# A change to a kernel

A Trainium2 kernel in Tile for eight cores. Each change is traced through the code before it is run; then its result is given, and at the end why.

## The inputs

From the reference program:

~~~python
D_MODEL = 1024
BATCH = 1
SEQ = 512
DEPTH = 1
GRID_W = 64
CTX_LEN = 256
HEAD_DIM = 64
NA_WIDTH = D_MODEL // 2
NA_HEADS = NA_WIDTH // HEAD_DIM
NA_ROWS = 8
NA_COLS = 16
CONV_CH = D_MODEL // 4
CONV_K = 3
FOURIER_WIDTH = D_MODEL - NA_WIDTH - CONV_CH
FOURIER_GROUPS = 4
FOURIER_GROUP_DIM = FOURIER_WIDTH // FOURIER_GROUPS
IN_WIDTH = 3 * NA_WIDTH + 3 * CONV_CH + FOURIER_WIDTH
N_EXPERTS = 16
CAPACITY_FACTOR = 2
EXPERT_HIDDEN = 256 * (-(-8 * D_MODEL // (3 * 256)))
N_MOD = 6
RMS_EPS = 1e-6
NEG_INF = -1e30
kernel_name = 'hybrid_na_conv_fourier_ec_block'
_drawn_inputs = setup_float32
def setup_float32(seed: int = 0) -> dict:
    key = jax.random.key(0)
    ks = jax.random.split(key, 20)
    d = D_MODEL
    nrm = lambda k, shape, s: jax.random.normal(k, shape, jnp.float32) * s
    return {
        'x': nrm(ks[0], (BATCH, SEQ, d), 1.0),
        'c': nrm(ks[1], (BATCH, d), 1.0),
        'ctx': nrm(ks[2], (BATCH, CTX_LEN, d), 1.0),
        'c_ctx': nrm(ks[3], (d,), 1.0),
        'w_mod': nrm(ks[4], (DEPTH, d, N_MOD * d), 0.5 * d ** -0.5),
        'b_mod': nrm(ks[5], (DEPTH, N_MOD * d), 0.02),
        'g_pre_mix': 1.0 + nrm(ks[6], (DEPTH, d), 0.05),
        'g_post_mix': 1.0 + nrm(ks[7], (DEPTH, d), 0.05),
        'g_pre_ffn': 1.0 + nrm(ks[8], (DEPTH, d), 0.05),
        'g_post_ffn': 1.0 + nrm(ks[9], (DEPTH, d), 0.05),
        'w_in': nrm(ks[10], (DEPTH, d, IN_WIDTH), d ** -0.5),
        'rpb': nrm(ks[11], (DEPTH, NA_HEADS, 2 * NA_ROWS - 1, 2 * NA_COLS - 1), 0.1),
        'conv_w': nrm(ks[12], (DEPTH, CONV_K, CONV_CH), CONV_K ** -0.5),
        'g_mix_out': 1.0 + nrm(ks[13], (DEPTH, d), 0.05),
        'w_out': nrm(ks[14], (DEPTH, d, d), d ** -0.5),
        'w_router': nrm(ks[15], (DEPTH, d, N_EXPERTS), d ** -0.5),
        'w_gate': nrm(ks[16], (DEPTH, N_EXPERTS, d, EXPERT_HIDDEN), d ** -0.5),
        'w_up': nrm(ks[17], (DEPTH, N_EXPERTS, d, EXPERT_HIDDEN), d ** -0.5),
        'w_down': nrm(ks[18], (DEPTH, N_EXPERTS, EXPERT_HIDDEN, d), EXPERT_HIDDEN ** -0.5),
    }
def setup_float32(seed=0):
    import zlib
    import numpy as np
    out = dict(_drawn_inputs(seed))
    spreads = {}
    factors = {'g_post_ffn': 3.803, 'rpb': 2.994}
    for name, (base, spread) in spreads.items():
        noise = np.random.default_rng([zlib.crc32(name.encode()), seed]).standard_normal(out[name].shape)
        drawn = base * np.exp(spread * noise) if base else spread * noise
        out[name] = jnp.asarray(drawn.astype(out[name].dtype))
    for name, factor in factors.items():
        out[name] = (out[name] * factor).astype(out[name].dtype)
    return out
def setup_inputs():
    return {k: jnp.asarray(v).astype(jnp.bfloat16) for k, v in setup_float32(0).items()}
~~~

## The kernel

This version passes the check below. Parts that the changes do not touch are left out, as marked.

~~~python
import numpy as np
import concourse.bass as bass
from concourse import mybir
BF = mybir.dt.bfloat16
F32 = mybir.dt.float32
ALU = mybir.AluOpType
ACTF = mybir.ActivationFunctionType
AX = mybir.AxisListType
EPS = 1e-6
TINY = 1e-37
def input_shard_spec():
    a = ("core_a", "core_b", "hbm")
# ... lines 13 to 20 left out
def _constants():
    p = np.arange(128)
    t2, ul, ur = np.meshgrid(np.arange(4), np.arange(16), np.arange(8), indexing="ij")
# ... lines 24 to 32 left out
    cl = p // 8
# ... lines 34 to 47 left out
def kernel(tc, ins, outs):
    import ml_dtypes
    nc = tc.nc
    V, A, T, G, SP = nc.vector, nc.scalar, nc.tensor, nc.gpsimd, nc.sync
# ... lines 52 to 58 left out
    def bc(ap, shape):
        return ap.to_broadcast(shape)
    from contextlib import ExitStack
    es = ExitStack()
    with es:
        ARENA = 54 * 1024
        NS = 37
        RING = es.enter_context(tc.sbuf_pool(name="ring", bufs=1))
        AR = es.enter_context(tc.sbuf_pool(name="arena", bufs=1))
        PS = es.enter_context(tc.psum_pool(name="ps", bufs=1))
        placed = {False: [], True: []}
        def al(name, shape, dt, a, b, top=False):
            size = int(np.prod(shape[1:])) * (4 if dt == F32 else 2)
            size = -(-size // 32) * 32
            off = 0
            for o, s in sorted((o, s) for o, s, pa, pb in placed[top] if not (pb < a or b < pa)):
                if o - off >= size:
                    break
                off = max(off, o + s)
            assert off + size <= (NS * 4096 if top else ARENA), (name, off + size)
            placed[top].append((off, size, a, b))
            if top:
                return RING.tile(list(shape), dt, name=name, tag=name, offset=NS * 4096 - off - size)
            return AR.tile(list(shape), dt, name=name, tag=name, offset=off)
# ... lines 83 to 88 stand in the diff
        gmat = al("gmat", [128, 128], F32, 0, 6)
        epsc = al("epsc", [128, 1], F32, 0, END)
        dmy = al("dmy", [128, 1], F32, 0, END)
        io64 = al("io64", [64, 64], F32, 0, END)
# ... lines 93 to 104 stand in the diff
        vstB = al("vstB", [35, 128], BF, 0, 3)
# ... lines 106 to 110 left out
        xr = al("xr", [128, 6, 1024], BF, 0, 2, top=True)
        w = al("w", [128, 8, 352], BF, 0, 2, top=True)
        cfs = al("cfs", [128, 1024], F32, 0, 4)
        dfts = al("dfts", [64, 64], F32, 0, 4)
        wrb = al("wrb", [128, 8, 16], BF, 0, 4)
# ... lines 116 to 128 stand in the diff
        for g in range(3):
            SP.dma_start(out=w[:, :, 64 * g:64 * g + 64], in_=win[:, :, bass.ds(pid * 64 + 512 * g, 64)])
# ... lines 131 to 136 stand in the diff
        G.dma_start(out=vstB[24:32, 0:64], in_=gm[0:512].rearrange("(r p) -> r p", p=64))
        G.dma_start(out=vstB[24:32, 64:96], in_=gm[512:768].rearrange("(r p) -> r p", p=32))
        G.dma_start(out=vstB[24:32, 96:128], in_=gm[768:1024].rearrange("(r p) -> r p", p=32))
        G.dma_start(out=vstB[32:35, 0:32], in_=ins["conv_w"][0])
        SP.dma_start(out=msk[:], in_=mask_d[:, :].rearrange("p (v f) -> p v f", v=3))
        SP.dma_start(out=dfts[:], in_=dft_d[bass.ds(pid % 2, 1), :, :].rearrange("a p f -> (a p) f"))
        SP.dma_start(out=wrb[:], in_=ins["w_router"][0].rearrange("(t p) e -> p t e", p=128))
        cfd = SP.dma_start(out=cfs[:], in_=cf_d[:, :])
        stream = [cfd]
        def wdma(out, in_):
            d = SP.dma_start(out=out, in_=in_)
            if len(stream) >= 3:
                tc.add_manual_dep(
                    d.ins, stream[-3].ins.name,
# ... lines 151 to 153 left out
            stream.append(d)
        nslot = [0]
        def slot(shape, n=1):
            i = nslot[0]
            nslot[0] += n
            return RING.tile(shape, BF, name=f"wt{i}", tag=f"wt{i}", offset=(i % NS) * 4096)
        wov = ins["w_out"][0]
        wo = slot([128, 8, 1024], 4)
        SP.dma_start(out=wo[0:64], in_=wov[0:512].rearrange("(r p) d -> p r d", p=64))
# ... lines 163 to 167 left out
        def load(store, key, shape, part, view):
# ... lines 169 to 172 left out
            jobs.append(job)
        def pump(upto):
            while jobs and nslot[0] < upto:
                jobs.pop(0)()
        def stream_expert(e):
            gv = ins["w_gate"][0, e].rearrange("(t p) f -> p t f", p=128)
            uv = ins["w_up"][0, e].rearrange("(t p) f -> p t f", p=128)
            dv = ins["w_down"][0, e].rearrange("(t p) d -> p t d", p=128)
# ... lines 181 to 190 left out
                        load(db, (cb, f0 // 8), [128, 8, 256], f1 - f0, dv[:, f0:f1, cb * 256:cb * 256 + 256])
# ... lines 192 to 202 stand in the diff
        V.memset(gmat[96:128, 96:128], 1.0 / 256)
        G.memset(onh[:], 1.0)
# ... lines 205 to 210 stand in the diff
        ex = al("ex", [128, 16], F32, 0, 0)
        A.activation(ex[:], vecc[:], ACTF.Exp, scale=-1.0)
        V.tensor_scalar(ex[:], ex[:], 1.0, None, ALU.add)
        V.reciprocal(ex[:], ex[:])
        sil = al("sil", [128, 16], F32, 0, 0)
        V.tensor_tensor(sil[:], vecc[:], ex[:], ALU.mult)
        s4 = al("s4", [128, 8, 4], BF, 0, 0)
# ... lines 218 to 237 stand in the diff
                T.matmul(pm[:, b, :], wmod[:, k, b * 128:(b + 1) * 128], s4[:, k, :], start=(k == 0), stop=(k == 7))
        pms = al("pms", [128, 6, 4], F32, 0, 0)
# ... lines 240 to 267 stand in the diff
                bc(bmod.unsqueeze(2), [128, 48, 2]), ALU.add)
# ... lines 269 to 274 stand in the diff
            wcl = al("wcl", [128, 8, 128], BF, 1, 3.1, top=True)
# ... lines 276 to 282 stand in the diff
                for kk in range(2):
# ... lines 284 to 304 stand in the diff
            cols = ((0, 128, 0), (128, 256, 0), (256, 352, 0), (64, 192, 1))
            pg = {}
            def project(gi):
                c0, c1, which = cols[gi]
                n = c1 - c0
                pp = ps((128, 256 if which else 512))
                hi, lo, src = (wch, wcl, cT) if which else (wh, wl, xT)
                o0 = 0 if which else c0
                for k in range(8):
# ... lines 314 to 319 stand in the diff
            tC = al("tC", [96, 512], F32, 3.4, 4, top=True)
            qT = al("qT", [64, 512], F32, 3, 4, top=True)
            kT = al("kT", [64, 640], F32, 3, 4, top=True)
            kcT = al("kcT", [64, 256], F32, 3, 4)
            vT = al("vT", [64, 640], F32, 3, 4, top=True)
# ... lines 325 to 330 stand in the diff
            pb = ps((128, 4, 2))
            bias = al("bias", [128, 4], F32, 2, 4)
            for gi, (c0, c1, which) in enumerate(cols):
                for k in range(8):
                    T.matmul(pb[0:c1 - c0, gi, :], w[:, k, c0:c1], shl[:, k, which, :], start=(k == 0), stop=(k == 7))
# ... lines 336 to 341 stand in the diff
            A.copy(R[:, 0:512].rearrange("p (c r) -> p r c", r=8), pr[:].rearrange("p (r c) -> p r c", r=8))
            pr2 = ps((128, 256))
# ... lines 344 to 370 stand in the diff
                T.matmul(p_[:, 0:256], qT[:, b * 128:(b + 1) * 128], kT[:, b * 128:b * 128 + 256], start=True, stop=False)
# ... lines 372 to 429 stand in the diff
            gh = al("gh", [128, 2, 64], F32, 4, 4, top=True)
            V.tensor_tensor(ef[:], ds_[:, 0:2, :], ds_[:, 2:4, :], ALU.add)
            V.tensor_tensor(gh[:], ds_[:, 0:2, :], ds_[:, 2:4, :], ALU.subtract)
            ab = al("ab", [128, 4, 64], F32, 4, 4, top=True)
            V.tensor_tensor(ab[:, 0, :], ef[:, 0, :], ef[:, 1, :], ALU.add)
            V.tensor_tensor(ab[:, 2, :], ef[:, 0, :], ef[:, 1, :], ALU.subtract)
            V.tensor_tensor(ab[:, 1, 0:32], gh[:, 0, 0:32], gh[:, 1, 32:64], ALU.subtract)
# ... lines 437 to 442 stand in the diff
            V.scalar_tensor_tensor(zc[:], zp[:, 2:514], cw[:, 2:3], zc[:], ALU.mult, ALU.add)
# ... lines 444 to 554 stand in the diff
            pa = ps()
            for r in range(8):
                for e in range(2):
# ... lines 558 to 585 stand in the diff
        slr = [al(f"sl{i}", [128, 2, 64], F32, 7, END) for i in range(2)]
        hidr = [al(f"hq{i}", [128, 2, 64], BF, 7, END) for i in range(2)]
        oT = al("oT", [128, 8, 64], BF, 7, END)
        oS = al("oS", [128, 1024], BF, 7, END)
        sgT = al("sgT", [128, 512], BF, 7, END)
        x1t = al("x1t", [64, 1024], F32, 7, END)
        g2t = al("g2t", [64, 1024], F32, 7, END)
        def gate_up(e, ci):
            pgu = ps((128, 2, 2, 64))
            for wi, store in enumerate((gt, ut)):
# ... lines 596 to 616 stand in the diff
# ... lines 617 to 621 left out
            for ci in range(NC):
# ... lines 623 to 625 left out
                if ci == 2:
                    pst = ps((128, 8, 64), BF)
                    for r in range(8):
                        T.transpose(pst[:, r, :], Sg[:, r, :, :].rearrange("p e s -> p (e s)"), idb[0:64, 0:64])
                    V.tensor_copy(sgT[:], pst[:].rearrange("p r t -> p (r t)"))
                    inc = cc.remote_dma_broadcast_einops(SGm[:], sgT[:], remote_sem=cc.sems[0], rearrange="R p (S t) -> S p R t")
# ... lines 632 to 634 left out
            pot = ps((64, 1024), BF)
            for d in range(8):
                T.transpose(pot[:, d * 128:(d + 1) * 128], oT[:, d, :], idb[:])
            V.tensor_copy(oS[0:64, :], pot[:])
            for cb in range(4):
                inc = cc.remote_dma_broadcast_einops(
                    OG[cb][0:64], oS[0:64, cb * 256:cb * 256 + 256], remote_sem=cc.sems[1 + cb], repeat="R p f -> S p R f")
# ... lines 642 to 649 left out
            for cb in range(4):
# ... lines 651 to 655 left out
                inc = cc.remote_dma_broadcast_einops(
                    OG[cb][64:128], oS[64:128, cb * 256:cb * 256 + 256], remote_sem=cc.sems[5 + cb], repeat="R p f -> S p R f")
                cc.wait_inc(cc.sems[5 + cb], inc, acquire=[OG[cb][64:128]])
            fr = al("fr", [64, 1], F32, 7, END)
            ob = al("ob", [64, 1024], BF, 7, END)
            for cb in range(4):
                pF = ps((64, 256))
                for r in range(8):
                    T.matmul(pF[:], SGm[:, r, :], OG[cb][:, r, :], start=(r == 0), stop=(r == 7))
                A.activation(jf[:], pF[:], ACTF.Square, accum_out=fs[:, cb:cb + 1])
                V.tensor_tensor(g2t[:, cb * 256:cb * 256 + 256], pF[:], g2t[:, cb * 256:cb * 256 + 256], ALU.mult)
        O = slot([64, 8, 1024], 4)
        with tc.collective(replica_groups=groups, shared_outs=[O[:]], sems=2) as cc:
            V.tensor_reduce(fr[:], fs[:], AX.X, ALU.add)
            A.activation(fr[:], fr[:], ACTF.Sqrt, bias=epsc[0:64], scale=1.0 / 1024)
            V.reciprocal(fr[:], fr[:])
            for q in range(2):
                sl_ = slice(q * 512, q * 512 + 512)
# ... lines 674 to 682 stand in the diff
            for l in range(8):
                (SP, A)[l % 2].dma_start(out=ov[l][:, :, sl_], in_=O[l * 8:(l + 1) * 8, :, sl_])
~~~

## The check

Each version is built for the chip and then run in the instruction-level simulator with its race detector on. The run must end, and the outputs must be finite and agree with the reference within bounds. A version can fail by a data race, a semaphore race, a deadlock, NaN or inf, wrong values, a read of memory that it has not written, or a refusal by the build. The simulator fills memory that was never written with NaN and refuses most reads of bytes that still belong to an earlier tile. Tile gives a tile its slot at its first write; tiles of one tag take their slots in the order in which the code first writes them, while other ready work may be reordered; a deadlock over slots is found when the kernel is built.

## Change 1, to the kernel above

~~~diff
--- before.py
+++ after.py
@@ -83,6 +83,12 @@
         def ps(shape=(128, 512), dt=F32, acc=False):
             return PS.tile(list(shape), dt, name="ps", tag="acc" if acc else "ps", bufs=1 if acc else 7)
         END = 99
+        bar = tc.no_sync_barrier
+        def warm(n, src):
+            p_ = ps()
+            for _ in range(n):
+                T.matmul(p_[:], idb[:], src, start=True, stop=True)
+            bar()
         idf = al("idf", [128, 128], F32, 0, END)
         idb = al("idb", [128, 128], BF, 0, END)
         ones = al("ones", [128, 128], F32, 0, END)
@@ -93,12 +99,14 @@
         vec = al("vec", [128, 104], F32, 0, 6)
         vecc = al("vecc", [128, 16], F32, 0, 6)
         modall = al("modall", [128, 8, 12], F32, 0, 6)
-        YR = al("YR", [128, 8, 64], F32, 0, 6)
+        YR = al("YR", [128, 8, 64], F32, 0, 5.2)
         G1 = al("G1", [128, 8], F32, 0, END)
         A2 = al("A2", [128, 8], F32, 0, END)
         SH2 = al("SH2", [128, 8], F32, 0, END)
         G2 = al("G2", [128, 8], F32, 0, END)
         x1 = al("x1", [128, 8, 64], F32, 0, END)
+        GA = al("GA", [128, 8], F32, 0, 6)
+        two = al("two", [128, 1], F32, 0, 6)
         wrf = al("wrf", [128, 8, 16], F32, 0, 6)
         vst0 = al("vst0", [16, 128], BF, 0, 0, top=True)
         vstA = al("vstA", [56, 128], BF, 0, 0, top=True)
@@ -116,13 +124,15 @@
         V.memset(vstB[:], 0.0)
         rows = lambda src: src.rearrange("(t p) -> t p", p=128)
         wmv = ins["w_mod"][0].rearrange("(t p) f -> p t f", p=128)
+        G.memset(idf[:], 0.0)
+        G.affine_select(out=idf[:], in_=idf[:], compare_op=ALU.not_equal, fill=1.0, base=0, pattern=[[-1, 128]], channel_multiplier=1)
+        bar()
+        SP.dma_start(out=vst0[0:8, :], in_=rows(ins["c"][0]))
+        A.dma_start(out=vst0[8:16, :], in_=rows(ins["c_ctx"]))
         A.dma_start(out=wmod[:], in_=wmv)
-        SP.dma_start(out=vst0[0:8, :], in_=rows(ins["c"][0]))
-        SP.dma_start(out=vst0[8:16, :], in_=rows(ins["c_ctx"]))
         SP.dma_start(out=rpbs[:], in_=ins["rpb"][0, 0])
         SP.dma_start(out=ohrs[:], in_=ohr_d[:, :].rearrange("d (k p) -> d k p", k=8))
-        A.dma_start(out=xr[:, 0:4, :], in_=ins["x"][0].rearrange("(i p) d -> p i d", p=128))
-        A.dma_start(out=xr[:, 4:6, :], in_=ins["ctx"][0].rearrange("(i p) d -> p i d", p=128))
+        SP.dma_start(out=xr[:, 0:4, :], in_=ins["x"][0].rearrange("(i p) d -> p i d", p=128))
         SP.dma_start(out=vstA[0:48, :], in_=rows(ins["b_mod"][0]))
         SP.dma_start(out=vstA[48:56, :], in_=rows(ins["g_pre_mix"][0]))
         win = ins["w_in"][0].rearrange("(t p) f -> p t f", p=128)
@@ -131,6 +141,7 @@
         SP.dma_start(out=w[:, :, 192:256], in_=win[:, :, bass.ds((pid // 2) * 64 + 2304, 64)])
         for g in range(3):
             SP.dma_start(out=w[:, :, 256 + 32 * g:288 + 32 * g], in_=win[:, :, bass.ds(pid * 32 + 1536 + 256 * g, 32)])
+        SP.dma_start(out=xr[:, 4:6, :], in_=ins["ctx"][0].rearrange("(i p) d -> p i d", p=128))
         for i, nm in enumerate(("g_post_mix", "g_pre_ffn", "g_post_ffn")):
             G.dma_start(out=vstB[8 * i:8 * i + 8, :], in_=rows(ins[nm][0]))
         gm = ins["g_mix_out"][0]
@@ -192,11 +203,11 @@
         stream_expert(0)
         stream_expert(1)
         pump(NS - 15)
-        G.memset(idf[:], 0.0)
-        G.affine_select(out=idf[:], in_=idf[:], compare_op=ALU.not_equal, fill=1.0, base=0, pattern=[[-1, 128]], channel_multiplier=1)
+        V.memset(epsc[:], EPS)
+        A.activation(dmy[:], epsc[:], ACTF.Exp)
         V.tensor_copy(idb[:], idf[:])
-        V.memset(epsc[:], EPS)
         V.memset(ones[:], 1.0 / 1024)
+        V.memset(two[:], 2.0 / 1024)
         V.memset(gmat[:], 0.0)
         V.memset(gmat[0:64, 0:64], 1.0 / 512)
         V.memset(gmat[64:96, 64:96], 1.0 / 256)
@@ -205,6 +216,13 @@
         G.affine_select(out=onh[:], in_=onh[:], compare_op=ALU.is_ge, fill=0.0, base=0, pattern=[[-8, 16]], channel_multiplier=1)
         G.affine_select(out=onh[:], in_=onh[:], compare_op=ALU.is_ge, fill=0.0, base=7, pattern=[[8, 16]], channel_multiplier=-1)
         G.iota(io64[:], pattern=[[1, 64]], base=0, channel_multiplier=0, allow_small_or_imprecise_dtypes=True)
+        natrow = al("natrow", [128, 512], F32, 0, 5.3)
+        natc = al("natc", [128, 8], F32, 0, 5.3)
+        G.iota(natrow[:].rearrange("p (c r) -> p c r", r=8), pattern=[[1, 64], [64, 8]], base=0, channel_multiplier=0, allow_small_or_imprecise_dtypes=True)
+        G.iota(natc[:], pattern=[[8, 8]], base=0, channel_multiplier=0, allow_small_or_imprecise_dtypes=True)
+        eT = al("eT", [128, 8, 48], BF, 0, 0, top=True)
+        V.memset(eT[:], 0.0)
+        bar()
         pvt = ps((128, 16), BF)
         T.transpose(pvt[:], vst0[:], idb[0:16, 0:16])
         V.tensor_copy(vecc[:], pvt[:])
@@ -218,20 +236,22 @@
         sv = sil[:].rearrange("p (c t) -> p t c", c=2)
         V.tensor_copy(s4[:, :, 0:2], sv)
         V.tensor_tensor(s4[:, :, 2:4], sv, s4[:, :, 0:2], ALU.subtract)
+        bar()
         pe_ = ps((128, 8, 31))
         for rk in range(8):
             T.matmul(pe_[:, rk, :], ohrs[:, rk, :], rpbs[:], start=True, stop=True)
-        eT = al("eT", [128, 8, 48], F32, 0, 0, top=True)
-        V.memset(eT[:], 0.0)
         V.tensor_copy(eT[:, :, 8:39], pe_[:])
-        bacc_ = al("bacc", [128, 32, 8], F32, 0, 2, top=True)
-        for cl in range(16):
+        bacc_ = al("bacc", [128, 32, 8], BF, 0, 2, top=True)
+        def shift(cl):
             s = 15 - cl
             src = eT[:, :, s:s + 32].rearrange("p r j -> p j r")
             if cl == 0:
                 V.tensor_scalar(bacc_[:], src, onh[:, 0:1], None, ALU.mult)
             else:
                 V.scalar_tensor_tensor(bacc_[:], src, onh[:, cl:cl + 1], bacc_[:], ALU.mult, ALU.add)
+        for cl in range(8):
+            shift(cl)
+        bar()
         pm = ps((128, 6, 4))
         for b in range(6):
             for k in range(8):
@@ -240,28 +260,28 @@
         V.tensor_copy(pms[:], pm[:])
         modl = al("modl", [128, 6, 2], F32, 0, 1)
         V.tensor_tensor(modl[:], pms[:, :, 0:2], pms[:, :, 2:4], ALU.add)
+        bar()
         Y = al("Y", [128, 512], F32, 3, 5)
         with tc.collective(replica_groups=groups, shared_outs=[modall[:], YR[:]], sems=2) as cc:
             inc = cc.remote_dma_broadcast_einops(
                 modall[:], modl[:].rearrange("p b c -> p (b c)"), remote_sem=cc.sems[0], repeat="R p f -> S p R f")
             cc.wait_inc(cc.sems[0], inc, acquire=[modall[:]])
-            natrow = al("natrow", [128, 512], F32, 0, 5)
-            natc = al("natc", [128, 8], F32, 0, 5)
-            G.iota(natrow[:].rearrange("p (c r) -> p c r", r=8), pattern=[[1, 64], [64, 8]], base=0, channel_multiplier=0, allow_small_or_imprecise_dtypes=True)
-            G.iota(natc[:], pattern=[[8, 8]], base=0, channel_multiplier=0, allow_small_or_imprecise_dtypes=True)
+            for cl in range(8, 16):
+                shift(cl)
             pvt = ps((128, 56), BF)
             T.transpose(pvt[:], vstA[:], idb[0:56, 0:56])
             V.tensor_copy(vec[:, 0:56], pvt[:])
             bmod, gpre = vec[:, 0:48], vec[:, 48:56]
+            bar()
             xT = al("xT", [128, 8, 512], BF, 1, 3.4, top=True)
             cT = al("cT", [128, 8, 256], BF, 1, 3.1, top=True)
             junk = al("junk", [128, 1024], BF, 1, 2, top=True)
-            junk2 = al("junk2", [128, 1024], BF, 1, 2, top=True)
             for k in range(8):
                 pt = ps((128, 512), BF)
                 for i in range(4):
                     T.transpose(pt[:, i * 128:(i + 1) * 128], xr[:, i, k * 128:(k + 1) * 128], idb[:])
                 (A.copy if k % 2 else V.tensor_copy)(xT[:, k, :].rearrange("p (c r) -> p r c", r=8), pt[:].rearrange("p (r c) -> p r c", r=8))
+            bar()
             mod = al("mod", [128, 48, 2], F32, 1, 4)
             V.tensor_tensor(
                 mod[:], modall[:].rearrange("p r (b c) -> p (r b) c", c=2),
@@ -269,6 +289,7 @@
             a1 = al("a1", [128, 2, 8], F32, 1, 2, top=True)
             for c in range(2):
                 V.scalar_tensor_tensor(a1[:, c, :], mod[:, 8:16, c], 1.0, gpre, ALU.add, ALU.mult)
+            bar()
             wh = al("wh", [128, 8, 352], BF, 1, 3.4, top=True)
             wl = al("wl", [128, 8, 352], BF, 1, 3.4, top=True)
             wch = al("wch", [128, 8, 128], BF, 1, 3.1, top=True)
@@ -276,7 +297,6 @@
             for k in range(8):
                 A.activation(wh[:, k, :], w[:, k, :], ACTF.Copy, scale=a1[:, 0, k:k + 1])
                 V.scalar_tensor_tensor(wl[:, k, :], w[:, k, :], a1[:, 0, k:k + 1], wh[:, k, :], ALU.mult, ALU.subtract)
-            for k in range(8):
                 G.tensor_scalar(wch[:, k, :], w[:, k, 64:192], a1[:, 1, k:k + 1], None, ALU.mult)
             for k in range(0, 8, 2):
                 pt = ps((128, 2, 256), BF)
@@ -284,21 +304,20 @@
                     for i in range(2):
                         T.transpose(pt[:, kk, i * 128:(i + 1) * 128], xr[:, 4 + i, (k + kk) * 128:(k + kk + 1) * 128], idb[:])
                 V.tensor_copy(cT[:, k:k + 2, :], pt[:])
+            bar()
             ss = al("ss", [128, 6], F32, 1, 2, top=True)
             rs = al("rs", [128, 6], F32, 1, 2, top=True)
             R = al("R", [128, 768], F32, 1, 3.4, top=True)
-            for i in range(4):
+            for i in range(6):
                 A.activation(junk[:], xr[:, i, :], ACTF.Square, accum_out=ss[:, i:i + 1])
             for k in range(8):
                 V.scalar_tensor_tensor(wcl[:, k, :], w[:, k, 64:192], a1[:, 1, k:k + 1], wch[:, k, :], ALU.mult, ALU.subtract)
-            for i in range(4, 6):
-                V.scalar_tensor_tensor(junk2[:], xr[:, i, :], 1.0, xr[:, i, :], ALU.mult, ALU.mult, accum_out=ss[:, i:i + 1])
-            A.activation(rs[:], ss[:], ACTF.Sqrt, bias=epsc[:], scale=1.0 / 1024)
-            A.activation(dmy[:], rs[:, 0:1], ACTF.Exp, scale=0.0)
-            V.reciprocal(rs[:], rs[:])
             shl = al("shl", [128, 8, 2, 2], BF, 1, 2, top=True)
             V.tensor_copy(shl[:, :, :, 0], mod[:, 0:8, :])
             V.tensor_tensor(shl[:, :, :, 1], mod[:, 0:8, :], shl[:, :, :, 0], ALU.subtract)
+            A.activation(rs[:], ss[:], ACTF.Sqrt, bias=epsc[:], scale=1.0 / 1024)
+            A.activation(dmy[:], rs[:, 0:1], ACTF.Exp, scale=0.0)
+            bar()
             BB = al("BB", [128, 3, 256], BF, 2, 4)
             V.tensor_tensor(
                 BB[:], bc(bacc_[:].rearrange("p j r -> p (j r)").unsqueeze(1), [128, 3, 256]), msk[:], ALU.add)
@@ -314,6 +333,7 @@
                     T.matmul(pp[0:n, :], hi[:, k, o0:o0 + n], src[:, k, :], start=(k == 0), stop=False)
                     T.matmul(pp[0:n, :], lo[:, k, o0:o0 + n], src[:, k, :], start=False, stop=(k == 7))
                 pg[gi] = pp
+                bar()
             tA = al("tA", [128, 512], F32, 3, 3.1, top=True)
             tD = al("tD", [128, 256], F32, 3.1, 3.2, top=True)
             tB = al("tB", [128, 512], F32, 3.2, 3.3, top=True)
@@ -325,6 +345,7 @@
             vcT = al("vcT", [64, 256], F32, 3, 4)
             fT = al("fT", [64, 512], F32, 3, 4, top=True)
             project(0)
+            project(3)
             for t in (kT, vT):
                 G.memset(t[:, 0:64], 0.0)
                 G.memset(t[:, 576:640], 0.0)
@@ -336,6 +357,9 @@
             for gi, (c0, c1, which) in enumerate(cols):
                 n = c1 - c0
                 V.tensor_reduce(bias[0:n, gi:gi + 1], pb[0:n, gi, :], AX.X, ALU.add)
+            bar()
+            project(1)
+            V.reciprocal(rs[:], rs[:])
             pr = ps()
             for i in range(4):
                 T.matmul(pr[:, i * 128:(i + 1) * 128], bc(rs[:, i:i + 1], [128, 128]), idf[:], start=True, stop=True)
@@ -344,27 +368,31 @@
             for i in range(2):
                 T.matmul(pr2[:, i * 128:(i + 1) * 128], bc(rs[:, 4 + i:5 + i], [128, 128]), idf[:], start=True, stop=True)
             A.copy(R[:, 512:768], pr2[:])
+            bar()
+            project(2)
             V.tensor_tensor(tA[:], pg[0][:], R[:, 0:512], ALU.mult)
+            A.activation(kT[:, 64:576], tA[64:128, :], ACTF.Identity, bias=bias[64:128, 0:1])
             V.tensor_scalar(qT[:], tA[0:64, :], bias[0:64, 0:1], 0.125, ALU.add, ALU.mult)
-            A.activation(kT[:, 64:576], tA[64:128, :], ACTF.Identity, bias=bias[64:128, 0:1])
-            project(3)
             V.tensor_tensor(tD[:], pg[3][:], R[:, 512:768], ALU.mult)
             V.tensor_scalar(kcT[:], tD[0:64, :], bias[0:64, 3:4], None, ALU.add)
             A.activation(vcT[:], tD[64:128, :], ACTF.Identity, bias=bias[64:128, 3:4])
-            project(1)
             V.tensor_tensor(tB[:], pg[1][:], R[:, 0:512], ALU.mult)
             V.tensor_scalar(vT[:, 64:576], tB[0:64, :], bias[0:64, 1:2], None, ALU.add)
             A.activation(
                 fT[:].rearrange("p (r c) -> p c r", r=8), tB[64:128, :].rearrange("p (c r) -> p c r", r=8),
                 ACTF.Identity, bias=bias[64:128, 1:2])
-            xm = al("xm", [128, 8, 64], BF, 3, 5)
+            bar()
+            V.tensor_tensor(tC[:], pg[2][0:96, :], R[0:96, 0:512], ALU.mult)
+            xm = al("xm", [128, 8, 64], BF, 3, END)
             G.tensor_copy(xm[:], xT[:, :, bass.ds(pid * 64, 64)])
+            G.tensor_copy(wrf[:], wrb[:])
             pvt = ps((128, 35), BF)
             T.transpose(pvt[:], vstB[:], idb[0:35, 0:35])
             V.tensor_copy(vec[:, 56:91], pvt[:])
             gpost, gpf, gpo = (vec[:, 56 + 8 * i:64 + 8 * i] for i in range(3))
             gmx = vec[:, 80:88]
             cw = vec[0:32, 88:91]
+            bar()
             pS = []
             for b in range(4):
                 p_ = ps()
@@ -372,58 +400,76 @@
                 T.matmul(p_[:, 0:256], idb[:], BB[:, (0, 1, 1, 2)[b], :], start=False, stop=True)
                 T.matmul(p_[:, 256:512], qT[:, b * 128:(b + 1) * 128], kcT[:], start=True, stop=True)
                 pS.append(p_)
-            project(2)
             pv = ps((128, 7, 64))
             for jx in range(5):
                 T.transpose(pv[:, jx, :], vT[:, jx * 128:(jx + 1) * 128], idf[0:64, 0:64])
             for jx in range(2):
                 T.transpose(pv[:, 5 + jx, :], vcT[:, jx * 128:(jx + 1) * 128], idf[0:64, 0:64])
-            vk = al("vk", [128, 7, 64], F32, 3.4, 4)
-            sS = []
-            for b in range(4):
-                mx = al(f"mx{b}", [128, 1], F32, 3, 4)
-                V.tensor_reduce(mx[:], pS[b][:], AX.X, ALU.max, negate=True)
-                sm = al(f"sm{b}", [128, 1], F32, 3, 4)
-                t = al(f"sS{b}", [128, 512], F32, 3.3, 4, top=True)
-                A.activation(t[:], pS[b][:], ACTF.Exp, bias=mx[:], accum_out=sm[:])
-                V.reciprocal(sm[:], sm[:])
-                V.tensor_scalar(t[:], t[:], sm[:], None, ALU.mult)
-                sS.append(t)
-                if b == 0:
-                    V.tensor_copy(vk[:], pv[:])
-                    V.tensor_tensor(tC[:], pg[2][0:96, :], R[0:96, 0:512], ALU.mult)
             pd = ps((128, 4, 64))
             for a in range(4):
                 T.matmul(pd[:, a, :], fT[:, a * 128:(a + 1) * 128], dfts[:], start=True, stop=True)
-            pna = ps((64, 512), acc=True)
-            def attend(b):
-                pT = ps()
-                for c in range(4):
-                    T.transpose(pT[:, c * 128:(c + 1) * 128], sS[b][:, c * 128:(c + 1) * 128], idf[:])
-                sT = al(f"sT{b}", [128, 512], F32, 4, 4, top=True)
-                (A.copy if b % 2 else V.tensor_copy)(sT[:], pT[:])
-                return sT
-            def values(b, sT):
-                for c, vi in enumerate((b, b + 1, 5, 6)):
-                    T.matmul(pna[:, b * 128:(b + 1) * 128], vk[:, vi, :], sT[:, c * 128:(c + 1) * 128], start=(c == 0), stop=(c == 3))
-            sTs = [attend(0), attend(1)]
-            values(0, sTs[0])
-            sTs.append(attend(2))
-            values(1, sTs[1])
-            sTs.append(attend(3))
-            values(2, sTs[2])
+            bar()
             bgS = al("bgS", [32, 512], F32, 3.6, 4, top=True)
             cgS = al("cgS", [32, 512], F32, 3.6, 4, top=True)
             uS = al("uS", [32, 512], F32, 3.6, 4, top=True)
-            G.tensor_scalar(bgS[:], tC[0:32, :], bias[0:32, 2:3], None, ALU.add)
+            zp = al("zp", [32, 514], F32, 3.6, 4, top=True)
             A.activation(cgS[:], tC[32:64, :], ACTF.Identity, bias=bias[32:64, 2:3])
             A.activation(uS[:], tC[64:96, :], ACTF.Identity, bias=bias[64:96, 2:3])
-            zp = al("zp", [32, 514], F32, 3.6, 4, top=True)
             G.memset(zp[:, 0:1], 0.0)
             G.memset(zp[:, 513:514], 0.0)
             G.tensor_tensor(
                 zp[:, 1:513].rearrange("p (r c) -> p c r", r=8), cgS[:].rearrange("p (c r) -> p c r", r=8),
                 uS[:].rearrange("p (c r) -> p c r", r=8), ALU.mult)
+            G.tensor_scalar(bgS[:], tC[0:32, :], bias[0:32, 2:3], None, ALU.add)
+            vk = al("vk", [128, 7, 64], F32, 3.4, 4)
+            sS, mx, sm = [], [], []
+            for b in range(4):
+                mx.append(al(f"mx{b}", [128, 1], F32, 3, 4))
+                sm.append(al(f"sm{b}", [128, 1], F32, 3, 4))
+                sS.append(al(f"sS{b}", [128, 512], F32, 3.3, 4, top=True))
+            def top(b):
+                V.tensor_reduce(mx[b][:], pS[b][:], AX.X, ALU.max, negate=True)
+                A.activation(sS[b][:], pS[b][:], ACTF.Exp, bias=mx[b][:], accum_out=sm[b][:])
+                bar()
+            def norm(b):
+                V.reciprocal(sm[b][:], sm[b][:])
+                V.tensor_scalar(sS[b][:], sS[b][:], sm[b][:], None, ALU.mult)
+                bar()
+            pna = ps((64, 512), acc=True)
+            sTs = [al(f"sT{b}", [128, 512], F32, 4, 4, top=True) for b in range(4)]
+            pTs = {}
+            def attend(b):
+                pT = pTs[b] = ps()
+                for c in range(4):
+                    T.transpose(pT[:, c * 128:(c + 1) * 128], sS[b][:, c * 128:(c + 1) * 128], idf[:])
+                bar()
+            def evac(b):
+                (V.tensor_copy if b == 0 else A.copy)(sTs[b][:], pTs[b][:])
+                bar()
+            def values(b):
+                for c, vi in enumerate((b, b + 1, 5, 6)):
+                    T.matmul(pna[:, b * 128:(b + 1) * 128], vk[:, vi, :], sTs[b][:, c * 128:(c + 1) * 128], start=(c == 0), stop=(c == 3))
+                bar()
+            top(0)
+            V.tensor_copy(vk[:], pv[:])
+            top(1)
+            norm(0)
+            attend(0)
+            top(2)
+            norm(1)
+            evac(0)
+            attend(1)
+            top(3)
+            norm(2)
+            evac(1)
+            values(0)
+            attend(2)
+            norm(3)
+            evac(2)
+            values(1)
+            attend(3)
+            evac(3)
+            values(2)
             ds_ = al("ds", [128, 4, 64], F32, 4, 4, top=True)
             V.tensor_copy(ds_[:], pd[:])
             ef = al("ef", [128, 2, 64], F32, 4, 4, top=True)
@@ -437,6 +483,11 @@
             V.tensor_tensor(ab[:, 1, 32:64], gh[:, 0, 32:64], gh[:, 1, 0:32], ALU.add)
             V.tensor_tensor(ab[:, 3, 0:32], gh[:, 0, 0:32], gh[:, 1, 32:64], ALU.add)
             V.tensor_tensor(ab[:, 3, 32:64], gh[:, 0, 32:64], gh[:, 1, 0:32], ALU.subtract)
+            pf = ps((32, 4, 128))
+            for t2 in range(4):
+                T.matmul(pf[:, t2, :], ab[:, t2, 0:32], cfs[:, t2 * 128:(t2 + 1) * 128], start=True, stop=False)
+                T.matmul(pf[:, t2, :], ab[:, t2, 32:64], cfs[:, 512 + t2 * 128:512 + (t2 + 1) * 128], start=False, stop=True)
+            bar()
             zc = al("zc", [32, 512], F32, 3.6, 4, top=True)
             V.tensor_scalar(zc[:], zp[:, 0:512], cw[:, 0:1], None, ALU.mult)
             V.scalar_tensor_tensor(zc[:], zp[:, 1:513], cw[:, 1:2], zc[:], ALU.mult, ALU.add)
@@ -444,111 +495,152 @@
             V.tensor_tensor(
                 Y[64:96, :].rearrange("p (c r) -> p c r", r=8), bgS[:].rearrange("p (c r) -> p c r", r=8),
                 zc[:].rearrange("p (r c) -> p c r", r=8), ALU.mult)
-            pf = ps((32, 4, 128))
-            for t2 in range(4):
-                T.matmul(pf[:, t2, :], ab[:, t2, 0:32], cfs[:, t2 * 128:(t2 + 1) * 128], start=True, stop=False)
-                T.matmul(pf[:, t2, :], ab[:, t2, 32:64], cfs[:, 512 + t2 * 128:512 + (t2 + 1) * 128], start=False, stop=True)
             A.copy(
                 Y[96:128, :].rearrange("p (l t r) -> p t l r", t=4, r=8),
                 pf[:].rearrange("p t (l r) -> p t l r", r=8))
-            values(3, sTs[3])
+            values(3)
             V.tensor_copy(Y[0:64, :], pna[:])
             A.activation(dmy[:], sTs[3][:, 0:1], ACTF.Sqrt, scale=0.0, bias=epsc[:])
-            pump(10 ** 6)
+            bar()
+            pump(NS)
             inc = cc.remote_dma_broadcast_einops(YR[:], Y[:], remote_sem=cc.sems[1], rearrange="R p (S t) -> S p R t")
             cc.wait_inc(cc.sems[1], inc, acquire=[YR[:]])
         HG = al("HG", [64, 8, 1024], BF, 5, 6)
         AF = al("AF", [64, 8, 2], F32, 5, 7)
         with tc.collective(replica_groups=groups, shared_outs=[AF[:], HG[:]], sems=2) as cc:
+            def ot(v):
+                return bc(v.unsqueeze(1), [128, 8, 64])
+            def od(v):
+                return bc(v.unsqueeze(2), [128, 8, 64])
             V.tensor_tensor(G1[:], mod[:, 16:24, 0], gpost, ALU.mult)
             V.scalar_tensor_tensor(A2[:], mod[:, 32:40, 0], 1.0, gpf, ALU.add, ALU.mult)
+            V.tensor_tensor(GA[:], G1[:], A2[:], ALU.mult)
             V.tensor_copy(SH2[:], mod[:, 24:32, 0])
             V.tensor_tensor(G2[:], mod[:, 40:48, 0], gpo, ALU.mult)
-            G.tensor_copy(wrf[:], wrb[:])
+            xA = al("xA", [128, 8, 64], F32, 5, 5.2)
+            xsq = al("xsq", [128, 8, 64], F32, 5, 5.1)
+            V.tensor_tensor(xA[:], xm[:], od(A2[:]), ALU.mult)
+            A.activation(xsq[:], xm[:], ACTF.Square)
             pc = ps((64, 16))
             for d in range(8):
                 T.matmul(pc[:], bc(SH2[:, d:d + 1], [128, 64]), wrf[:, d, :], start=(d == 0), stop=(d == 7))
             shr = al("shr", [64, 16], F32, 5, 5)
-            V.tensor_copy(shr[:], pc[:])
-            sq = al("sq", [128, 8, 64], F32, 5, 5)
-            sr = al("sr", [128, 64], F32, 5, 5)
-            rg = al("rg", [128, 64], F32, 5, 5)
-            yn = al("yn", [128, 8, 64], F32, 5, 5)
-            yhl = al("yhl", [128, 2, 8, 64], BF, 5, 5)
-            def ot(v):
-                return bc(v.unsqueeze(1), [128, 8, 64])
-            def od(v):
-                return bc(v.unsqueeze(2), [128, 8, 64])
-            def rstd(mat):
-                V.tensor_reduce(sr[:], sq[:].rearrange("p r t -> p t r"), AX.X, ALU.add)
-                pq = ps((128, 64))
-                T.matmul(pq[:], mat[:], sr[:], start=True, stop=True)
-                A.activation(rg[:], pq[:], ACTF.Sqrt, bias=epsc[:])
-                V.reciprocal(rg[:], rg[:])
-            A.activation(sq[:], YR[:], ACTF.Square)
-            V.tensor_tensor(yn[:], YR[:], od(gmx), ALU.mult)
-            rstd(gmat)
-            V.tensor_tensor(yn[:], yn[:], ot(rg[:]), ALU.mult)
-            A.copy(yhl[:, 0], yn[:])
-            V.tensor_tensor(yhl[:, 1], yn[:], yhl[:, 0], ALU.subtract)
-            mt = al("mt", [128, 8, 512], BF, 5, 6)
+            A.copy(shr[:], pc[:])
+            px_ = ps((64, 16))
+            for d in range(8):
+                T.matmul(px_[:], xA[:, d, :], wrf[:, d, :], start=(d == 0), stop=(d == 7))
+            xr_ = al("xAwr", [64, 16], F32, 5, 5)
+            A.copy(xr_[:], px_[:])
+            def colsum(src, col):
+                p_ = ps((64, 1))
+                for d in range(8):
+                    T.matmul(p_[:], src[:, d, :], col, start=(d == 0), stop=(d == 7))
+                return p_
+            p_ = colsum(xsq, ones[:, 0:1])
+            sxx = al("sxx", [64, 1], F32, 5, 5)
+            A.copy(sxx[:], p_[:])
+            xAT = al("xAT", [64, 1024], F32, 5, 5)
+            for q in range(2):
+                p_ = ps((64, 512))
+                for dd in range(4):
+                    T.transpose(p_[:, dd * 128:(dd + 1) * 128], xA[:, 4 * q + dd, :], idf[:])
+                A.copy(xAT[:, q * 512:q * 512 + 512], p_[:])
             natd = al("natd", [128, 1], F32, 4, 5)
             pt64 = ps((64, 1))
             T.matmul(pt64[:], natrow[0:1, 0:64], ones[0:1, 0:1], start=True, stop=True)
             for hh in range(2):
                 A.activation(natd[hh * 64:hh * 64 + 64, 0:1], pt64[:], ACTF.Copy, scale=1024.0)
             V.tensor_scalar(natc[:], natc[:], natd[:, 0:1], None, ALU.add)
+            bar()
+            warm(12, wo[:, 0, 0:512])
+            sq = al("sq", [128, 8, 64], F32, 5.15, 5.45)
+            sr = al("sr", [128, 64], F32, 5.15, 5.2)
+            rgr = al("rgr", [128, 64], F32, 5.15, 5.3)
+            yn = al("yn", [128, 8, 64], F32, 5.15, 5.3)
+            yhl = al("yhl", [128, 2, 8, 64], BF, 5.15, 5.3)
+            A.activation(sq[:], YR[:], ACTF.Square)
+            V.tensor_tensor(yn[:], YR[:], od(gmx), ALU.mult)
+            V.tensor_reduce(sr[:], sq[:].rearrange("p r t -> p t r"), AX.X, ALU.add)
+            pq = ps((128, 64))
+            T.matmul(pq[:], gmat[:], sr[:], start=True, stop=True)
+            A.activation(rgr[:], pq[:], ACTF.Sqrt, bias=epsc[:])
+            V.reciprocal(rgr[:], rgr[:])
+            bar()
+            warm(7, wo[:, 0, 0:512])
+            V.tensor_tensor(yn[:], yn[:], ot(rgr[:]), ALU.mult)
+            A.copy(yhl[:, 0], yn[:])
+            V.tensor_tensor(yhl[:, 1], yn[:], yhl[:, 0], ALU.subtract)
+            bar()
+            mt = al("mt", [128, 8, 512], BF, 5.2, 6)
             for r in range(8):
                 V.tensor_scalar(mt[:, r, :], natrow[:], natc[:, r:r + 1], -TINY, ALU.is_lt, ALU.mult)
-            po = ps((128, 8, 64))
-            for d in range(8):
-                for h in range(2):
+            po = ps((128, 8, 64), acc=True)
+            for h in range(2):
+                for d in range(8):
                     for r in range(8):
-                        T.matmul(po[:, d, :], wo[:, r, d * 128:(d + 1) * 128], yhl[:, h, r, :], start=(r == 0 and h == 0), stop=(r == 7 and h == 1))
+                        T.matmul(
+                            po[:, d, :], wo[:, r, d * 128:(d + 1) * 128], yhl[:, h, r, :],
+                            start=(r == 0 and h == 0 and d == 0), stop=(r == 7 and h == 1 and d == 7))
+            bar()
+            pump(NS + 4)
+            uA = al("uA", [128, 8, 64], F32, 5.4, 5.5)
+            ux = al("ux", [128, 8, 64], F32, 5.4, 5.5)
+            usq = al("usq", [128, 8, 64], F32, 5.4, 5.5)
             A.activation(sq[:], po[:], ACTF.Square)
             V.tensor_tensor(x1[:], po[:], od(G1[:]), ALU.mult)
-            rstd(ones)
-            V.tensor_tensor(x1[:], x1[:], ot(rg[:]), ALU.mult)
-            V.tensor_tensor(x1[:], x1[:], xm[:], ALU.add)
-            A.activation(sq[:], x1[:], ACTF.Square)
-            h2 = al("h2", [128, 8, 64], F32, 5, 5)
-            V.tensor_tensor(h2[:], x1[:], od(A2[:]), ALU.mult)
-            V.tensor_reduce(sr[:], sq[:].rearrange("p r t -> p t r"), AX.X, ALU.add)
+            V.tensor_tensor(uA[:], x1[:], od(A2[:]), ALU.mult)
+            A.activation(usq[:], x1[:], ACTF.Square)
+            V.tensor_tensor(ux[:], x1[:], xm[:], ALU.mult)
+            bar()
+            spo = colsum(sq, ones[:, 0:1])
+            rg = al("rg", [64, 1], F32, 5, END)
+            A.activation(rg[:], spo[:], ACTF.Sqrt, bias=epsc[0:64])
+            suu = colsum(usq, ones[:, 0:1])
             pl = ps((64, 16))
             for d in range(8):
-                T.matmul(pl[:], h2[:, d, :], wrf[:, d, :], start=(d == 0), stop=(d == 7))
-            pq1 = ps((64, 1))
-            T.matmul(pq1[:], sr[:], ones[:, 0:1], start=True, stop=True)
-            pq = ps((128, 64))
-            T.matmul(pq[:], ones[:], sr[:], start=True, stop=True)
+                T.matmul(pl[:], uA[:, d, :], wrf[:, d, :], start=(d == 0), stop=(d == 7))
+            sux = colsum(ux, two[:, 0:1])
+            bar()
+            pUT = []
+            for q in range(2):
+                p_ = ps((64, 512))
+                for dd in range(4):
+                    T.transpose(p_[:, dd * 128:(dd + 1) * 128], uA[:, 4 * q + dd, :], idf[:])
+                pUT.append(p_)
+            bar()
+            ms = al("ms", [64, 1], F32, 5, 5)
             rc1 = al("rc1", [64, 1], F32, 5, 5)
-            A.activation(rc1[:], pq1[:], ACTF.Sqrt, bias=epsc[0:64])
-            A.activation(rg[:], pq[:], ACTF.Sqrt, bias=epsc[:])
-            A.activation(dmy[0:64], rc1[:], ACTF.Exp, scale=0.0)
-            V.reciprocal(rc1[:], rc1[:])
             lg = al("lg", [64, 16], F32, 5, 5)
-            V.scalar_tensor_tensor(lg[:], pl[:], rc1[:], shr[:], ALU.mult, ALU.add)
             lm = al("lm", [64, 1], F32, 5, 5)
-            V.tensor_reduce(lm[:], lg[:], AX.X, ALU.max, negate=True)
             aff = al("aff", [64, 16], F32, 5, 6)
             ls = al("ls", [64, 1], F32, 5, 5)
+            V.reciprocal(rg[:], rg[:])
+            V.tensor_copy(lm[:], sux[:])
+            V.scalar_tensor_tensor(ms[:], suu[:], rg[:], lm[:], ALU.mult, ALU.add)
+            V.scalar_tensor_tensor(ms[:], ms[:], rg[:], sxx[:], ALU.mult, ALU.add)
+            A.activation(rc1[:], ms[:], ACTF.Sqrt, bias=epsc[0:64])
+            A.activation(dmy[0:64], rc1[:], ACTF.Exp, scale=0.0)
+            V.scalar_tensor_tensor(lg[:], pl[:], rg[:], xr_[:], ALU.mult, ALU.add)
+            V.reciprocal(rc1[:], rc1[:])
+            V.scalar_tensor_tensor(lg[:], lg[:], rc1[:], shr[:], ALU.mult, ALU.add)
+            V.tensor_reduce(lm[:], lg[:], AX.X, ALU.max, negate=True)
+            bar()
             A.activation(aff[:], lg[:], ACTF.Exp, bias=lm[:], accum_out=ls[:])
-            V.reciprocal(rg[:], rg[:])
+            y2 = al("y2", [64, 1024], F32, 5.6, 6)
+            hm = al("hm", [64, 1024], BF, 5.6, 6)
+            V.scalar_tensor_tensor(y2[:, 0:512], pUT[0][:], rg[:], xAT[:, 0:512], ALU.mult, ALU.add)
             V.reciprocal(ls[:], ls[:])
             V.tensor_scalar(aff[:], aff[:], ls[:], None, ALU.mult)
+            bar()
             inc = cc.remote_dma_broadcast_einops(AF[:], aff[:], remote_sem=cc.sems[0], rearrange="R p (S e) -> S p R e")
             cc.wait_inc(cc.sems[0], inc, acquire=[AF[:]])
-            V.tensor_tensor(h2[:], h2[:], ot(rg[:]), ALU.mult)
-            h2b = al("h2b", [128, 8, 64], BF, 5, 5)
-            V.tensor_tensor(h2b[:], h2[:], od(SH2[:]), ALU.add)
-            ph = ps((64, 1024), BF)
-            for d in range(8):
-                T.transpose(ph[:, d * 128:(d + 1) * 128], h2b[:, d, :], idb[:])
-            hm = al("hm", [64, 1024], BF, 5, 6)
-            A.copy(hm[:], ph[:])
+            A.activation(hm[:, 0:512], y2[:, 0:512], ACTF.Copy, scale=rc1[:])
+            V.scalar_tensor_tensor(y2[:, 512:1024], pUT[1][:], rg[:], xAT[:, 512:1024], ALU.mult, ALU.add)
+            A.activation(hm[:, 512:1024], y2[:, 512:1024], ACTF.Copy, scale=rc1[:])
             A.activation(dmy[0:64], ls[:], ACTF.Silu, scale=0.0)
             inc = cc.remote_dma_broadcast_einops(HG[:], hm[:], remote_sem=cc.sems[1], repeat="R p f -> S p R f")
             cc.wait_inc(cc.sems[1], inc, acquire=[HG[:]])
+            bar()
             acol = al("acol", [128, 8], F32, 6, 6)
             for e in range(2):
                 A.copy(acol[e * 64:(e + 1) * 64, :], AF[:, :, e])
@@ -558,28 +650,37 @@
                     T.matmul(
                         pa[e * 64:(e + 1) * 64, r * 64:(r + 1) * 64], bc(AF[:, r, e:e + 1], [64, 64]), idf[0:64, 0:64],
                         start=True, stop=True)
+            bar()
+            warm(16, mt[:, 0, :])
             rank = al("rank", [128, 8], F32, 6, 6)
             jk = al("jk", [128, 512], BF, 6, 6)
             for r in range(8):
                 V.scalar_tensor_tensor(
                     jk[:], pa[:], acol[:, r:r + 1], mt[:, r, :], ALU.subtract, ALU.is_gt, accum_out=rank[:, r:r + 1])
             rk2 = al("rk2", [64, 2, 8], F32, 6, 6)
-            S = al("S", [64, 8, 2, 64], BF, 6, 6)
+            S = al("S", [64, 2, 8, 64], BF, 6, 7)
+            xsT = al("xsT", [128, 2, 8, 64], BF, 6, END)
+            Sg = al("Sg", [64, 8, 2, 64], BF, 6, 7)
+            def select(e):
+                V.tensor_tensor(
+                    S[:, e], bc(io64[:].unsqueeze(1), [64, 8, 64]), bc(rk2[:, e, :].unsqueeze(2), [64, 8, 64]), ALU.is_equal)
+            def gather(e):
+                px = ps((128, 8, 64))
+                for d in range(8):
+                    for r in range(8):
+                        T.matmul(px[:, d, :], HG[:, r, d * 128:(d + 1) * 128], S[:, e, r, :], start=(r == 0), stop=(r == 7))
+                V.tensor_tensor(xsT[:, e], px[:], od(SH2[:]), ALU.add)
+                bar()
+            V.tensor_copy(rk2[:, 0, :], rank[0:64, :])
+            select(0)
+            A.copy(rk2[:, 1, :], rank[64:128, :])
+            select(1)
+            bar()
+            gather(0)
             for e in range(2):
-                A.copy(rk2[:, e, :], rank[e * 64:(e + 1) * 64, :])
-                V.tensor_tensor(
-                    S[:, :, e, :], bc(io64[:].unsqueeze(1), [64, 8, 64]), bc(rk2[:, e, :].unsqueeze(2), [64, 8, 64]), ALU.is_equal)
-            xsT = al("xsT", [128, 8, 128], BF, 6, END)
-            for q in range(2):
-                px = ps((128, 4, 128))
-                for dd in range(4):
-                    d = 4 * q + dd
-                    for r in range(8):
-                        T.matmul(px[:, dd, :], HG[:, r, d * 128:(d + 1) * 128], S[:, r, :, :].rearrange("p e s -> p (e s)"), start=(r == 0), stop=(r == 7))
-                (A.copy if q else V.tensor_copy)(xsT[:, 4 * q:4 * q + 4, :], px[:])
-            Sg = al("Sg", [64, 8, 2, 64], BF, 6, 7)
-            for e in range(2):
-                G.tensor_tensor(Sg[:, :, e, :], S[:, :, e, :], bc(AF[:, :, e].unsqueeze(2), [64, 8, 64]), ALU.mult)
+                G.tensor_tensor(Sg[:, :, e, :], S[:, e], bc(AF[:, :, e].unsqueeze(2), [64, 8, 64]), ALU.mult)
+            gather(1)
+        pump(10 ** 6)
         OG = [al(f"OG{cb}", [128, 8, 256], BF, 7, END) for cb in range(4)]
         SGm = al("SGm", [128, 8, 64], BF, 7, END)
         hid1 = al("hid1", [128, 22, 64], BF, 7, END)
@@ -596,21 +697,26 @@
                 t = store[e, ci]
                 for f in range(2):
                     for k in range(8):
-                        T.matmul(pgu[:, wi, f, :], t[:, k, f * 128:(f + 1) * 128], xsT[:, k, e * 64:(e + 1) * 64], start=(k == 0), stop=(k == 7))
+                        T.matmul(pgu[:, wi, f, :], t[:, k, f * 128:(f + 1) * 128], xsT[:, e, k, :], start=(k == 0), stop=(k == 7))
             sl = slr[ci % 2]
             A.activation(sl[:], pgu[:, 0], ACTF.Silu)
             hid = hidr[ci % 2][:] if e == 0 else hid1[:, 2 * ci:2 * ci + 2, :]
             V.tensor_tensor(hid, sl[:], pgu[:, 1], ALU.mult)
             return hid
         def token_rows(q):
+            sl_ = slice(q * 512, q * 512 + 512)
+            p0 = ps((64, 512), BF)
             p1 = ps((64, 512))
             p2 = ps((64, 512))
             for dd in range(4):
                 d = 4 * q + dd
-                T.transpose(p1[:, dd * 128:(dd + 1) * 128], x1[:, d, :], idf[:])
-                T.matmul(p2[:, dd * 128:(dd + 1) * 128], bc(G2[:, d:d + 1], [128, 64]), idf[:], start=True, stop=True)
-            A.copy(x1t[:, q * 512:(q + 1) * 512], p1[:])
-            A.copy(g2t[:, q * 512:(q + 1) * 512], p2[:])
+                c_ = slice(dd * 128, dd * 128 + 128)
+                T.transpose(p0[:, c_], xm[:, d, :], idb[:])
+                T.transpose(p1[:, c_], x1[:, d, :], idf[:])
+                T.matmul(p2[:, c_], bc(G2[:, d:d + 1], [128, 64]), idf[:], start=True, stop=True)
+            A.copy(x1t[:, sl_], p0[:])
+            V.scalar_tensor_tensor(x1t[:, sl_], p1[:], rg[:], x1t[:, sl_], ALU.mult, ALU.add)
+            A.copy(g2t[:, sl_], p2[:])
         with tc.collective(replica_groups=groups, shared_outs=[t[:] for t in OG] + [SGm[:]], sems=9) as cc:
             pD0 = ps((128, 8, 64), acc=True)
             def down0(ci, hid):
@@ -674,9 +780,6 @@
                 V.scalar_tensor_tensor(ob[:, sl_], g2t[:, sl_], fr[:], x1t[:, sl_], ALU.mult, ALU.add)
                 inc = cc.remote_dma_broadcast_einops(O[:, :, sl_], ob[:, sl_], remote_sem=cc.sems[q], repeat="R p f -> S p R f")
                 cc.wait_inc(cc.sems[q], inc, acquire=[O[:, :, sl_]])
-        global PK
-        PK = [(t, max(o + z for o, z, _, _ in placed[t])) for t in placed]
-        print("PEAK", PK)
         ov = outs[0][0].rearrange("(r R l) d -> l r R d", r=8, R=8)
         for q in range(2):
             sl_ = slice(q * 512, q * 512 + 512)
~~~

### Trace

**Step 1. The diff, in order.**
- `bar` (`tc.no_sync_barrier`) and `warm` appear; `warm` writes one `ps` bank and nobody reads it.
- `YR` shortens to phases 0 to 5.2; `GA` and `two` are new.
- DMAs for `vst0` and `xr` move; `idf` is built earlier.
- `natrow` and `natc` move to setup, phases 0 to 5.3. `eT` and `bacc_` become BF, and the 16 shifts are split 8 and 8.
- Statistics and `wch` are reordered, and `junk2` goes.
- Projections run in order 0, 3, 1, 2; `xm` lives 3 to END.
- Attention splits into `top`, `norm`, `attend`, `evac`, `values`.
- The mixer tail gets `xA`, `xsq`, `shr`, `xAwr`, `sxx`, `xAT`, then tiles of phases 5.15 to 5.6. `po` moves to tag `acc`, with one `start`.
- `S`, `xsT`, `gather` and `token_rows` change shape; `rg` is `[64,1]`; the debug print goes.

**Step 2. Early tiles and the bias table.** Does BF lose bits in `eT` and `bacc_`? `rpb` is bf16 and `ohrs` appears to be a one-hot selection, so `pe_` holds bf16 values. `onh` after its two selects keeps `p - 8c` between 0 and 7, so one nonzero term enters each partition. The sums stay exact. `idf` and `idb` are written before `T.transpose(pvt[:], vst0[:], idb[0:16, 0:16])`. `two` is filled by `V.memset(two[:], 2.0 / 1024)`.

**Step 3. PSUM slots in the projections.** With 7 `ps` slots, the order is pg0, pg3, pb, pg1, pr, pr2, pg2: exactly seven. `pb` is released by the four reductions into `bias` before project(1), and `pr`, `pr2` by the copies into `R`. The following `pvt` finds a free slot. Then pS0 to pS3, `pv` and `pd` hold six; `pT` 0 takes a seventh, and `top(0)` and the `vk` copy free more before `pT` 1. No cycle forms.

**Step 4. `po` with one start.** The order is h, then d, then r; `start` is true only at (0,0,0). The Trainium skill's PSUM page says that `first_mm` clears the bits of the whole 2 KiB bank on the quadrants written, and that a later matmul without it overwrites where the bit is clear. `po` is 8 x 64 x 4 = 2048 bytes, one bank on 128 partitions. For d = 1, r = 0, h = 0 the bits are clear, so it overwrites; with h = 1 it adds. Correct. The `acc` slot is free because `V.tensor_copy(Y[0:64, :], pna[:])` precedes it.

**Step 5. The algebra of the tail.** With u = po*G1, x1 = u*rg + x. The mean square becomes suu*rg^2 + sux*rg + sxx, with `two` supplying 2/1024. `lg` is (pl*rg + xA·W)*rc1 + shr. `hm` omits SH2 and `gather` adds it, valid for one-hot S. `token_rows` rebuilds x1 from `xm` and `x1*rg`. All agree.

**Step 6. Arena lifetimes.** `al` ignores a placed tile when `pb < a`. Tiles declared (5, 5) are therefore invisible to a tile starting at 5.15. Which (5, 5) tiles are read after phase 5.15 work?
- `shr`: `V.scalar_tensor_tensor(lg[:], lg[:], rc1[:], shr[:], ...)`.
- `xr_`: in the first `lg`. `sxx`: in `ms`. `xAT`: in both `y2` lines.
All stand after `sq`, `sr`, `rgr`, `yn`, `yhl`, `mt` and `uA` are written. Whether bytes coincide depends on first fit, so add it up.

Bottom arena in order: idf 512, idb 256, ones 512, gmat 512, epsc 32, dmy 32, io64 256 reach 2112. vec 416, vecc 64, modall 384, YR 2048 reach 5024. G1, A2, SH2, G2 add 128; x1 2048 gives 7200; GA, two 64; wrf 512 gives 7776. All of these live past 5.15. `vstB` is 7776 to 8032 and ends at 3. Lines 106 to 110 are left out; let them use h bytes, presumably setup tiles (`msk`, `rpbs`, `ohrs`, `onh`, `wmod`) dead by phase 5. Then cfs, dfts, wrb (to phase 4) take 4608, so `natrow` starts at 12640 + h.

At phase 5, `HG` (16384) does not fit below `natrow` for any modest h. `AF` (64) takes 7776 to 7840.

**Step 7. Case one: `Y` is not in the low gap.** `xA` takes 7840 to 9888, `xsq` 9888 to 11936, `shr` 11936 to 12000, `xr_` to 12064, `sxx` to 12096. At 5.15 `xsq` (5 to 5.1) is expired, so `sq` (2048) takes 9888 to 11936. `sr` is `[128, 64]` F32, 256 bytes, phases 5.15 to 5.2. Its first gap begins at 11936, since `shr`, `xr_` and `sxx` are ignored. It gets 11936 to 12192, on all three.

**Step 8. Case two: h is at least 2048 and `Y` (3 to 5) sits at 8032.** `xA` no longer fits in 7840 to 8032, but `shr` 7840, `xr_` 7904 and `sxx` 7968 do. At 5.15 `Y` is ignored too, and 7840 to 10080 is 2240 bytes before an `xA` at 10080. `sq` takes 7840 to 9888, over the same three tiles. With smaller dead tiles such as `kcT` at 8032 instead, the hole after `AF` still opens past 8032 at 5.15, and a 256-byte tile again lands on `shr`. Only a hidden tile at 8032 that lives past 5.15 would shield them, and none of the names with unseen declarations is read that late.

**Step 9. What the overlap does.** Take `sr`. `V.tensor_reduce(sr[:], ...)` is its first write, so it must wait for `shr`'s release, which depends on all accessors. The last accessor is the second `lg` instruction. That reads the first `lg`, which reads `pl`, which reads `uA`, then `x1`, `po`, `yhl`, `yn`, `rgr`, `pq`, and finally `sr`. The chain closes on itself. In case two the chain is the same through `sq`: its first Square feeds `sr`. Reordering cannot break a data cycle.

**Step 10. Other lifetimes, briefly.** `YR` is last read before any tile starting above 5.2 is written. `yhl` ends at 5.3, and `uA` at 5.4 follows `po`. `sq` ends at 5.45, and `y2` at 5.6 follows `spo`. These close by data order. `rg` is (5, END), so it sees the (5, 5) tiles. `Sg` and `S` keep 6 to 7.

**Step 11. Weighing.** The arithmetic and the banks hold. The fault is the (5, 5) declarations of `shr`, `xAwr`, `sxx` and `xAT` beside fractional phases: a later tile placed on their bytes waits for readers that need that tile. The forecast is a slot deadlock found at the build, less likely a refused read of overwritten bytes. The remaining doubt is the unseen placement in lines 106 to 110.

Verdict before the run: it deadlocks (chance of passing: 12 in 100).

### Result

The version deadlocked.

~~~text
concourse.bass_interp.DeadlockException: Deadlock detected!
Tile sr_911 (needed by I-917, InstTensorReduce from kernel.py::563) is waiting for a slot of tag 'sr' (without tag= or offset=, a tile's tag is its name) of pool 'arena' (bufs=1); live tiles on the bytes of that tag's free slots: shr_852, sxx_874, xAwr_863.
If tiles on the same bytes must be live at the same time, give one of them other bytes, for example with offset= or a larger ring window.
Core 0, ins I-919, InstMatmult from kernel.py::565 deadlocked waiting for instruction I-917, InstTensorReduce from kernel.py::563 to complete in instruction I-919
Core 0, ins I-920, InstActivation from kernel.py::566 deadlocked waiting for instruction I-919, InstMatmult from kernel.py::565 to complete in instruction I-920
Core 0, ins I-921, InstReciprocal from kernel.py::567 deadlocked waiting for instruction I-920, InstActivation from kernel.py::566 to complete in instruction I-921
Core 0, ins I-922, InstTileBarrier from kernel.py::568 deadlocked waiting for instruction I-920, InstActivation from kernel.py::566 to start in instruction I-922
Core 0, ins I-922, InstTileBarrier from kernel.py::568 deadlocked waiting for instruction I-917, InstTensorReduce from kernel.py::563 to start in instruction I-922
Core 0, ins I-922, InstTileBarrier from kernel.py::568 deadlocked waiting for instruction I-919, InstMatmult from kernel.py::565 to start in instruction I-922
Core 0, ins I-922, InstTileBarrier from kernel.py::568 deadlocked waiting for instruction I-921, InstReciprocal from kernel.py::567 to start in instruction I-922
Core 0, ins I-924, InstMatmult from kernel.py::90 deadlocked waiting for instruction I-919, InstMatmult from kernel.py::565 to start in instruction I-924
Core 0, ins I-924, InstMatmult from kernel.py::90 deadlocked waiting for instruction I-922, InstTileBarrier from kernel.py::568 to start in instruction I-924
[cut]
~~~

## Trying a fix

Step 9 found this: `sr_911` (I-917) waits on `shr_852`, `sxx_874` and `xAwr_863`, declared (5, 5). `xAT` slips alike; `ms`, `rc1`, `lg`, `lm` and `ls` ignore `mt` and are invisible to `y2`. The repair here makes the declared lifetimes overlap as the uses do.

~~~diff
--- before.py
+++ after.py
@@ -525,10 +525,10 @@
             for d in range(8):
                 T.matmul(pc[:], bc(SH2[:, d:d + 1], [128, 64]), wrf[:, d, :], start=(d == 0), stop=(d == 7))
-            shr = al("shr", [64, 16], F32, 5, 5)
+            shr = al("shr", [64, 16], F32, 5, 5.6)
             A.copy(shr[:], pc[:])
             px_ = ps((64, 16))
             for d in range(8):
                 T.matmul(px_[:], xA[:, d, :], wrf[:, d, :], start=(d == 0), stop=(d == 7))
-            xr_ = al("xAwr", [64, 16], F32, 5, 5)
+            xr_ = al("xAwr", [64, 16], F32, 5, 5.6)
             A.copy(xr_[:], px_[:])
             def colsum(src, col):
@@ -538,7 +538,7 @@
                 return p_
             p_ = colsum(xsq, ones[:, 0:1])
-            sxx = al("sxx", [64, 1], F32, 5, 5)
+            sxx = al("sxx", [64, 1], F32, 5, 5.6)
             A.copy(sxx[:], p_[:])
-            xAT = al("xAT", [64, 1024], F32, 5, 5)
+            xAT = al("xAT", [64, 1024], F32, 5, 5.6)
             for q in range(2):
                 p_ = ps((64, 512))
@@ -609,10 +609,10 @@
                 pUT.append(p_)
             bar()
-            ms = al("ms", [64, 1], F32, 5, 5)
-            rc1 = al("rc1", [64, 1], F32, 5, 5)
-            lg = al("lg", [64, 16], F32, 5, 5)
-            lm = al("lm", [64, 1], F32, 5, 5)
+            ms = al("ms", [64, 1], F32, 5.5, 5.6)
+            rc1 = al("rc1", [64, 1], F32, 5.5, 5.6)
+            lg = al("lg", [64, 16], F32, 5.5, 5.6)
+            lm = al("lm", [64, 1], F32, 5.5, 5.6)
             aff = al("aff", [64, 16], F32, 5, 6)
-            ls = al("ls", [64, 1], F32, 5, 5)
+            ls = al("ls", [64, 1], F32, 5.5, 5.6)
             V.reciprocal(rg[:], rg[:])
             V.tensor_copy(lm[:], sux[:])
~~~

The allocator now keeps `sr`, `mt`, `uA`, `y2` and `hm` off the tiles still to be read, and the late scalars off `mt`. The new risk is space: `xAT` holds 4096 bytes more while `mt` is placed. A likely layout ends `mt` near 50500 plus the left-out bytes, against 55296. A later fault hidden by this one, in values or in another slot, remains possible. Passing is more likely than not. Chance of passing: 66 in 100.

The patched version passed the check.

The run confirms that the deadlock is gone; the patched version was not run on a chip. The patch cures the fault for the check, since the program's placement itself changes. It gives up only the reuse of those bytes up to phase 5.6 and keeps the rest of the change. The hunks for `xAT`, `ms`, `rc1`, `lg`, `lm` and `ls` were not tested alone, so their need is not proven. The space figure for `mt` guessed at left-out lines.

## Why change 1 failed

The rule is printed in the kernel: `al` skips a placed tile when `pb < a` or `b < pa`. Bytes can thus be given again by declared phase while the old tile still has readers ahead. Before the change the tail used whole phases: the scratch tiles `sq`, `sr`, `rg` and `yn` were declared `5, 5` as `shr` was, so `al` kept them all apart, however late the `lg` line read `shr`. The fractional starts took that protection away.

On a chip. The build stops while the instructions are being ordered, so no program exists and nothing reaches a chip.

The trace in hindsight. Steps 6, 7 and 9 decided it and hold. Steps 7 and 8 rested on the left-out size h; the message names `sr`, not the earlier `sq`, so it fits step 7.

Step 8 never places printed `xm` (1024 bytes, `3, END`), but its "Only a hidden tile at 8032 that lives past 5.15 would shield them" is not upset by it: `kcT`, also 1024 bytes, is declared earlier for `3, 4`, so first fit gives `kcT` the lower place.

Steps 6 and 11 are too narrow in naming only four tiles. `rc1` and `ls`, also `5, 5`, are read after `y2` (5.6) is first written; if `y2` took the bytes of `rc1`, the `hm` line would close a like cycle. The rule also works the other way: `ms`, `rc1`, `lg`, `lm` and `ls` were placed without regard to `mt` (`5.2, 6`), whose last readers, the `rank` lines, need `aff` and so `lm`. Neither overlap was shown by a run. The patched version declares these five `5.5, 5.6`, which closes both, and ends `xAT` at 5.6.

Step 10 says that `S` keeps phases 6 to 7. Only `Sg` keeps them: the change itself lengthens `S` from `6, 6` to `6, 7`. This has no part in the failure.

To carry over. When a change splits hand-given lifetimes into fractional phases, compare each old tile's start and end phase with its first write and last reader in the code, because a later tile placed on its bytes may feed that very reader, and an old tile may itself be placed on a newer one that is still needed.
